# A change to a kernel

A Trainium2 kernel in raw Bass. Each change is traced through the code before it is run; then its result is given, and at the end why.

## The inputs

From the reference program:

~~~python
D_MODEL = 1024
BATCH = 1
SEQ = 128
DEPTH = 1
DEC_BATCH = 1
DEC_SEQ = 512
PAST_LEN = 128
GRID_W = 64
D_MIX = D_MODEL
GLA_HEADS = 4
GLA_WIDTH = D_MIX // 2
GLA_DV = GLA_WIDTH // GLA_HEADS
GLA_DK = GLA_DV // 2
GLA_LOWRANK = 16
GLA_GATE_NORM = 16.0
GLA_CHUNK = 64
SGU_WIDTH = D_MIX - GLA_WIDTH
SGU_GROUPS = 4
SGU_CH = SGU_WIDTH // SGU_GROUPS
SGU_CHUNK = 128
N_EXPERTS = 16
EC_CAPACITY_FACTOR = 2
D_EXPERT = 2048
EPS = 1e-6
QK_W = GLA_HEADS * GLA_DK
OFF_Q = 0
OFF_K = OFF_Q + QK_W
OFF_V = OFF_K + QK_W
OFF_G = OFF_V + GLA_WIDTH
OFF_AF = OFF_G + GLA_WIDTH
OFF_AB = OFF_AF + GLA_LOWRANK
OFF_U = OFF_AB + GLA_LOWRANK
OFF_SV = OFF_U + SGU_WIDTH
D_IN = OFF_SV + SGU_WIDTH
kernel_name = "hybrid_gla_sgu_ecmoe_diffusion_step"
_drawn_inputs = setup_inputs
def setup_inputs(seed: int = 0) -> dict:
    key = jax.random.key(seed)
    ks = jax.random.split(key, 32)
    f32 = jnp.float32
    nrm = lambda i, shape, s: jax.random.normal(ks[i], shape, f32) * s
    st_shape = (DEC_BATCH, DEPTH, GLA_HEADS, GLA_DK, GLA_DV)
    return {
        "x_prompt": nrm(0, (BATCH, SEQ, D_MODEL), 1.0),
        "x_sample": nrm(1, (DEC_BATCH, DEC_SEQ, D_MODEL), 1.0),
        "state_gla_fwd": nrm(2, st_shape, 0.5),
        "state_gla_bwd": nrm(3, st_shape, 0.5),
        "c": nrm(4, (DEC_BATCH, D_MODEL), 1.0),
        "c_ctx": nrm(5, (D_MODEL,), 1.0),
        "ada_w": nrm(6, (DEPTH, D_MODEL, 6 * D_MODEL), 0.5 * D_MODEL ** -0.5),
        "ada_b": nrm(7, (DEPTH, 6 * D_MODEL), 0.02),
        "norm1_w": 1.0 + nrm(8, (DEPTH, D_MODEL), 0.02),
        "w_in": nrm(9, (DEPTH, D_MODEL, D_IN), D_MODEL ** -0.5),
        "gla_wa2_f": nrm(10, (DEPTH, GLA_LOWRANK, QK_W), GLA_LOWRANK ** -0.5),
        "gla_ba_f": nrm(11, (DEPTH, QK_W), 0.1),
        "gla_wa2_b": nrm(12, (DEPTH, GLA_LOWRANK, QK_W), GLA_LOWRANK ** -0.5),
        "gla_ba_b": nrm(13, (DEPTH, QK_W), 0.1),
        "gla_norm_w": 1.0 + nrm(14, (DEPTH, GLA_DV), 0.02),
        "sgu_norm_w": 1.0 + nrm(15, (DEPTH, SGU_WIDTH), 0.02),
        "sgu_ws": nrm(16, (DEPTH, SGU_GROUPS, SGU_CHUNK, SGU_CHUNK), SGU_CHUNK ** -0.5),
        "sgu_bs": 1.0 + nrm(17, (DEPTH, SGU_GROUPS, SGU_CHUNK), 0.02),
        "w_out": nrm(18, (DEPTH, D_MIX, D_MODEL), D_MIX ** -0.5),
        "norm2_w": 1.0 + nrm(19, (DEPTH, D_MODEL), 0.02),
        "router_w": nrm(20, (DEPTH, D_MODEL, N_EXPERTS), D_MODEL ** -0.5),
        "exp_w1": nrm(21, (DEPTH, N_EXPERTS, D_MODEL, D_EXPERT), D_MODEL ** -0.5),
        "exp_w3": nrm(22, (DEPTH, N_EXPERTS, D_MODEL, D_EXPERT), D_MODEL ** -0.5),
        "exp_w2": nrm(23, (DEPTH, N_EXPERTS, D_EXPERT, D_MODEL), D_EXPERT ** -0.5),
        "final_norm_w": 1.0 + nrm(24, (D_MODEL,), 0.02),
    }
def setup_inputs(seed=0):
    import zlib
    import numpy as np
    out = dict(_drawn_inputs(seed))
    spreads = {}
    factors = {'state_gla_fwd': 8.0,
     'state_gla_bwd': 8.0,
     'gla_norm_w': 8.0,
     'sgu_norm_w': 8.0,
     'sgu_bs': 8.0,
     'norm2_w': 8.0,
     'final_norm_w': 2.873}
    for name, (base, spread) in spreads.items():
        noise = np.random.default_rng([zlib.crc32(name.encode()), seed]).standard_normal(out[name].shape)
        drawn = base * np.exp(spread * noise) if base else spread * noise
        out[name] = __import__('jax').numpy.asarray(drawn.astype(out[name].dtype))
    for name, factor in factors.items():
        out[name] = (out[name] * factor).astype(out[name].dtype)
    return out
~~~

## The kernel

This version passes the check below. Parts that the changes do not touch are left out, as marked.

~~~python
from contextlib import ExitStack
import numpy as np
import concourse.bass as bass
from concourse import mybir
ALU = mybir.AluOpType
ACT = mybir.ActivationFunctionType
F32 = mybir.dt.float32
I32 = mybir.dt.int32
U32 = mybir.dt.uint32
AX_X = mybir.AxisListType.X
P = 128
D = 1024
KT = D // P
SAMPLE, PROMPT = 512, 128
TILES = (SAMPLE + PROMPT) // P
ST = SAMPLE // P
TOK = SAMPLE + PROMPT
HEADS, DK, DV = 4, 64, 128
CH = 64
# ... lines 20 to 23 left out
GROUPS = 4
EXPERTS = 16
FE = 2048
CAP_S, CAP_P = 2 * SAMPLE // EXPERTS, 2 * PROMPT // EXPERTS
# ... lines 28 to 30 left out
LAST = EXPERTS - 1
COL_QK, COL_V, COL_G, COL_A, COL_U, COL_SV = 0, 512, 1024, 1536, 1568, 2080
BANKS = 8
ADA_ORDER = list(range(12))
PAIRS = KT // 2
CHUNK_F = 4096
RING = 6
TRUNK_RING = 3
ZERO_PRODUCTS = 2
V_C, V_CCTX, V_ADAB, V_N1, V_SGUW, V_BA, V_GLAW, V_ROWS = 0, 8, 16, 64, 72, 76, 80, 81
# ... lines 41 to 44 left out
def shape_constants():
# ... lines 46 to 58 left out
    token = np.arange(SAMPLE)[None, :]
    row_of = (token // GRID_W == np.arange(SAMPLE // GRID_W)[:, None]).astype(np.float32)
    col_of = (token[:, 0:P] % GRID_W == np.arange(GRID_W)[:, None]).astype(np.float32)
    return table, np.concatenate([emb(SAMPLE // GRID_W), row_of], axis=1), np.concatenate([emb(GRID_W), col_of], axis=1)
FRONT = {("cvec",): 1, ("posC",): 4, ("posR", 0): 5, ("posR", 1): 6, ("posR", 2): 7, ("posR", 3): 0, ("vec",): 1, ("adaF", 0): 1, ("adaG", 0): 6,
         ("xT", 0): 2, ("adaF", 1): 7, ("xT", 1): 3, ("adaG", 1): 6, ("xT", 2): 4, ("xT", 3): 5, ("qkS", 0): 1, ("qkS", 1): 2, ("qkS", 2): 0,
# ... lines 65 to 71 stand in the diff
    names = list(FRONT)
    names += [("qkP",), ("wsT",)]
    names += [("aS",), ("aP",)] + [("zS", h) for h in range(HEADS)] + [("zP",)]
# ... lines 75 to 81 stand in the diff
    for t in range(2, TILES + 1):
        if t < TILES:
            names += [("attF", t), ("attB", t)]
        names += [("o", t - 1)]
        if t == 2:
            names += [("mix", ST)]
        names += ([("logit", t - 4)] if t >= 4 else []) + [("out", t - 2, 0)]
        if t == 2:
            names += [("bias",)]
        names += [("mT", t - 1)]
        if t >= 3:
            names += [("hT", t - 3, 0), ("hT", t - 3, 1)]
        names += [("out", t - 2, 1)]
# ... lines 95 to 102 stand in the diff
        bank = FRONT.get(name, PLACED.get(name))
        if bank is None:
            bank, turn = turn % BANKS, turn + 1
# ... lines 106 to 108 left out
JOB, TRUNK_IN_BANK = job_numbers()
# ... lines 110 to 115 left out
PART = 32
PADDED = 3 * PART
PARTS = 3
EXPERT_CHUNKS = [(which, k2) for k2 in range(KT // 2) for which in range(2)]
ADA = [("ada", 512 * c) for c in range(12)]
EXTRA = ("first", "second")
TRUNK_CHUNKS = [(ADA[0], 0), (ADA[1], 1), (("in", COL_QK), 2), (ADA[2], "first"), (ADA[3], "second"), (ADA[4], 0), (("in", COL_V), 1),
                (ADA[5], 2), (("in", COL_G), 0), (ADA[6], 1), (ADA[7], 2), (ADA[8], 1), (("in", COL_U), 0), (("in", COL_SV), 2), (ADA[9], 1),
                (("out", 0), 0), (("out", 512), 1), (ADA[10], 2), (ADA[11], 2)]
CHUNK_OF = {c: n for n, (c, slot) in enumerate(TRUNK_CHUNKS)}
CHUNK_SLOT = [slot for c, slot in TRUNK_CHUNKS]
def loads_up_to(n):
    return CHUNK_SLOT[:n + 1].count(CHUNK_SLOT[n])
# ... lines 129 to 146 stand in the diff
    with ExitStack() as ctx:
        def sb(name, cols):
            return ctx.enter_context(nc.sbuf_tensor(name, [P, cols], F32))
        def sem(name):
            return ctx.enter_context(nc.semaphore(name))
        ring = sb("ring", RING * CHUNK_F)
        consts = sb("consts", 3 * P + TOK)
# ... lines 154 to 156 left out
        keep = consts[:, 3 * P:3 * P + TOK]
        logit_parts = consts[:, 3 * P + 512:3 * P + TOK]
        vecs = sb("vecs", 96)
        vecs2 = sb("vecs2", 3 * KT)[:].rearrange("p (i k) -> p i k", i=3)
        bias_two = sb("bias_two", EXPERTS)[0:2]
        x1_scale = sb("x1_scale", TILES)
# ... lines 163 to 171 left out
        x_rows = sb("x", TILES * D)
        x = x_rows[:].rearrange("p (t d) -> p t d", t=TILES)
        feat = sb("feat", TILES * D)
        hT = feat[:].rearrange("p (k n) -> p k n", k=KT)
        xn2 = feat[:].rearrange("p (t d) -> p t d", t=TILES)
        probs = sb("probs", TILES * EXPERTS)[:].rearrange("p (t e) -> p t e", t=TILES)
        stats = sb("stats", 160)
        logits = sb("logits", TILES * EXPERTS)[:].rearrange("p (t e) -> p t e", t=TILES)
        ones = sb("ones", 1)[:]
        chunk_decay = sb("chunk_decay", HEADS * CHUNKS)[:].rearrange("p (h n) -> p h n", h=HEADS)
        up = TRUNK_RING * CHUNK_F
# ... lines 183 to 192 left out
        both = sb("both", 15872)
# ... lines 194 to 213 left out
        sgu_sq = both[:, 13824:14336]
# ... lines 215 to 252 left out
        y = both[0:PADDED, 12800:13824]
        last_y_p = both[0:PART, 12800:13824]
# ... lines 255 to 260 stand in the diff
            return ada_rows[:, ADA_ORDER.index(c5) % 2, :]
        def gate2_sums(half, w):
            if half == 0:
                return feat[:, 4096 + 512 * w:4608 + 512 * w]
# ... lines 265 to 276 left out
        slot_loaded = [sem(f"slot_loaded{s}") for s in range(RING)]
        side_loaded = {m: sem(f"side_loaded_{name}") for m, name in SIDE.items()}
# ... lines 279 to 319 left out
        gathered = sem("gathered")
        gathered_p = sem("gathered_p")
# ... lines 322 to 350 left out
        xn_ready = sem("xn_ready")
        xn_prompt_ready = sem("xn_prompt_ready")
# ... lines 353 to 358 stand in the diff
        exp_cum = sem("exp_cum")
        exp_neg = sem("exp_neg")
# ... lines 361 to 370 left out
        s_ready = sem("s_ready")
# ... lines 372 to 377 left out
        x1_rs = sem("x1_rs")
        group_sum_ready = sem("group_sum_ready")
        xn2_ready = sem("xn2_ready")
        router_amp_ready = sem("router_amp_ready")
        max_ready = sem("max_ready")
        exp_ready = sem("exp_ready")
# ... lines 384 to 390 left out
        state_saved = sem("state_saved")
        def bank(n):
            return psum[:, n % BANKS, :]
        def wait_filled(eng, n):
            eng.wait_ge(psum_filled[n % BANKS], n // BANKS + 1)
        def wait_stored(eng, n):
            eng.wait_ge(psum_stored[n % BANKS], n // BANKS + 1)
        def wait_bank_free(pe, n):
            if n >= BANKS:
                wait_stored(pe, n - BANKS)
        def filled(ins, n):
            ins.then_inc(psum_filled[n % BANKS], 1)
        def stored(ins, n):
            ins.then_inc(psum_stored[n % BANKS], 1)
# ... lines 405 to 416 left out
        def chunk(slot):
            return ring[:, slot * CHUNK_F:(slot + 1) * CHUNK_F]
        def wait_trunk_chunk(pe, n):
            slot = CHUNK_SLOT[n]
            if slot in EXTRA:
                pe.wait_ge(extra_loaded[slot], 16)
# ... lines 423 to 429 stand in the diff
                return side[m]
            at = 0 if first else 1
            slot = place_of(m, at)
            if first:
                pe.wait_ge(slot_loaded[slot], 16 * (loads_before(m, at) + 1))
            else:
                per_expert = EXPERT_LOADS // RING
                pe.wait_ge(slot_loaded[slot], 16 * (loads_before(m, at) + 1 - per_expert) + expert * (16 * per_expert))
            return chunk(slot)
        def wait_trunk_chunk_read(sp, n):
            name, col = TRUNK_CHUNKS[n][0]
            if name == "ada" and col == 0:
                wait_filled(sp, JOB["adaF", 1])
            elif name == "ada" and col // 512 in SUMMED:
                sp.wait_ge(ada_step, 2 * KT * (col // 512 - 3))
            elif name == "ada" and col // 512 >= 10:
                sp.wait_ge(gate2_step, 2 * KT * (col // 512 - 9))
            elif name == "ada":
# ... lines 448 to 454 stand in the diff
        def wait_expert_chunk_read(sp, m, expert):
            back, m = (1, m + EXPERT_LOADS) if m < 0 else (0, m)
            when = expert - back
            if m < 6:
                sp.wait_ge(w13_read, m + 1 + when * 6)
            elif m < 8:
                wait_role_filled(sp, ("R1_2", "R3_2")[m - 6], when)
            elif m < 11:
                sp.wait_ge(w2_read, m - 7 + when * 3)
            else:
                wait_role_filled(sp, "Y_A", when)
# ... lines 466 to 468 left out
        in_k = w_in[0].rearrange("(k p) n -> p k n", p=P)
# ... lines 470 to 476 left out
        def _(sp):
# ... lines 478 to 483 left out
            for c, (piece, loaded) in enumerate(first_pieces):
                if c == 0:
                    for kt, owns in enumerate(((ada_first_loaded, ada_first_loaded), (ada_second_loaded, loaded))):
                        for half, own in enumerate(owns):
                            sp.dma_start(piece.rearrange("p (k s n) -> p k s n", k=KT, s=2)[:, :, half, P * kt:P * (kt + 1)],
                                         ada_k[:, :, D * half + P * kt:D * half + P * (kt + 1)]).then_inc(own, 16)
                for half, own in enumerate((ada_shift_loaded[c], loaded) if c > 0 else ()):
                    sp.dma_start(piece.rearrange("p (k s n) -> p k s n", k=KT, s=2)[:, :, half, :],
                                 ada_k[:, :, D * half + 256 * c:D * half + 256 * (c + 1)]).then_inc(own, 16)
                if c == 1:
                    sp.dma_start(x[:, ST, :], prompt_x).then_inc(x_loaded[ST], 16)
                sp.dma_start(qk_slot[:, 2 * c:2 * c + 2, :], in_k[:, 2 * c:2 * c + 2, COL_QK:COL_QK + 512])\
                    .then_inc(qk_pair_loaded[c] if c < PAIRS - 1 else slot_loaded[2], 16)
            def load_expert_chunk(m, expert, first=False):
                slot = place_of(m, 0 if first else 1)
                place, loaded = (side[m], side_loaded[m]) if first and m in SIDE else (chunk(slot), slot_loaded[slot])
                if m < 8:
                    which, k2 = EXPERT_CHUNKS[m]
                    src = (w1, w3)[which][0, bass.ds(expert, 1)].rearrange("a (p k) n -> p (a k) n", p=P)[:, 2 * k2:2 * k2 + 2, :]
                    dst = place.rearrange("p (k n) -> p k n", k=2)
                else:
                    src = w2[0, bass.ds(expert, 1)].rearrange("a (p k) n -> p (a k) n", p=P)[:, (m - 8) * 4:(m - 8) * 4 + 4, :]
                    dst = place.rearrange("p (k n) -> p k n", k=4)
                sp.dma_start(dst, src).then_inc(loaded, 16)
            for n, ((name, col), slot) in enumerate(TRUNK_CHUNKS):
                if n < 5:
                    continue
                if slot not in EXTRA and chunk_before(slot, n) is not None:
                    wait_trunk_chunk_read(sp, chunk_before(slot, n))
                src = {"ada": ada_k, "in": in_k, "out": out_k}[name][:, :, col:col + 512]
                sp.dma_start(chunk(slot).rearrange("p (k n) -> p k n", k=KT), src).then_inc(slot_loaded[slot], 16)
                if n == 5:
                    sp.dma_start(consts[:, P:], table[:, P:3 * P + TOK]).then_inc(consts_loaded, 16)
# ... lines 517 to 523 left out
                if n == 14:
                    sp.wait_ge(fin_ready, 1)
                    sp.dma_start(new_f[0, 0].rearrange("h d e -> d h e"), fin[0:DK, :, :]).then_inc(state_saved, 16)
# ... lines 527 to 553 stand in the diff
            for m in range(EXPERT_LOADS):
                if m == 9:
                    sp.wait_ge(acc_saved, 16 * (TILES + LAST))
                    for t in OUT_ORDER:
                        sp.dma_start(x[:, t, :], acc_dram[t * P:(t + 1) * P, :]).then_inc(acc_loaded[t], 16)
                wait_expert_chunk_read(sp, m - RING, LAST)
                load_expert_chunk(m, LAST)
# ... lines 561 to 566 left out
            sp.wait_ge(state_saved, 32)
            sp.wait_ge(last_saved, 32)
        @block.gpsimd
        def _(pool):
# ... lines 571 to 580 left out
            pool.dma_start(w_a, in_k[:, :, COL_A:COL_A + 2 * LOWRANK]).then_inc(wa_loaded, 16)
# ... lines 582 to 604 left out
            def gather(expert):
                for part in range(PARTS):
                    pool.indirect_dma_start(out=xq[:, part, :], out_offset=None, in_=xn2_dram.rearrange("t (a n) -> (t a) n", a=4),
                                            in_offset=bass.IndirectOffsetOnAxis(ap=slot_quarter[:, part, expert:expert + 1], axis=0))\
                        .then_inc(gathered, 16)
# ... lines 610 to 614 left out
                for w in range(2):
                    pool.dma_start(gate2_sums(half, w)[0:1, :], ada_b[:, lo:lo + 512]).then_inc(gate2_bias_loaded[half], 16)
            for t in range(2):
# ... lines 618 to 623 stand in the diff
            double_diagonal(2)
            for t in range(ST):
                save_rows(t)
                if t + 3 < TILES:
# ... lines 628 to 639 stand in the diff
            pool.indirect_dma_start(out=xe_rows_p, out_offset=None, in_=xn2_dram,
                                    in_offset=bass.IndirectOffsetOnAxis(ap=slot_first_p[0:CAP_P, 0:1], axis=0)).then_inc(gathered_p, 16)
# ... lines 642 to 646 left out
            for expert in range(LAST):
# ... lines 648 to 654 left out
            pool.wait_ge(acc_saved, 16 * (TILES + LAST))
# ... lines 656 to 674 left out
        def _(pe):
            def ada_product(c5, steps=range(2)):
                if c5 < PAIRS:
                    pe.wait_ge(ada_shift_loaded[c5], 16)
                w = wait_trunk_chunk(pe, CHUNK_OF["ada", 512 * c5])
# ... lines 680 to 688 left out
            def ada_first_product(half):
                pe.wait_ge(ada_first_loaded, 32)
                if half == 1:
                    pe.wait_ge(ada_second_loaded, 16)
                    wait_trunk_chunk(pe, CHUNK_OF["ada", 0])
# ... lines 694 to 726 left out
            def project(name, col, tiles=range(TILES)):
                w = wait_trunk_chunk(pe, CHUNK_OF["in", col])
# ... lines 729 to 799 left out
            wait_trunk_chunk(pe, CHUNK_OF["in", COL_QK])
# ... lines 801 to 887 left out
            def attention(t):
# ... lines 889 to 891 left out
                for hd in range(HEADS):
                    for d, n in enumerate(jobs):
                        rows = slice(d * DK, (d + 1) * DK)
                        for half in range(2):
                            own = slice((2 * t + half) * CH, (2 * t + half + 1) * CH)
# ... lines 897 to 933 left out
            def gate_channels(gr):
                w = wait_trunk_chunk(pe, CHUNK_OF["in", COL_U])
                n = JOB["uS", gr]
                wait_bank_free(pe, n)
                for kt in range(KT):
# ... lines 939 to 950 stand in the diff
            sum_rows(8)
# ... lines 952 to 958 stand in the diff
            attention(1)
            wait_stored(pe, JOB["wsT",])
            project("sv", COL_SV, [0])
            sum_rows(9)
            project("sv", COL_SV, [1])
# ... lines 964 to 966 left out
            for t in range(2, TILES):
                project("sv", COL_SV, [t])
                mix_channels(t - 1)
            def spare_products(name, at, count):
                wait_bank_free(pe, JOB[(name,) + at])
                for i in range(count):
                    nc.tensor.matmul(bank(JOB[(name,) + at])[:, 0:3 * P], ident, consts[:, 0:3 * P], start=True, stop=True)
            def mix_turn(t):
                pe.wait_ge(o_ready, t + 1)
                n = JOB["mT", t]
# ... lines 977 to 980 left out
            def mix_out(t, half, behind=None, steps=range(KT)):
                w = wait_trunk_chunk(pe, CHUNK_OF["out", 512 * half])
# ... lines 983 to 990 stand in the diff
                    if behind is not None and kt == behind[0]:
                        behind[1]()
                if steps[-1] == KT - 1:
                    filled(mm, n)
            def by_row(rows):
                return rows.rearrange("p (m k) -> p k m", k=KT)
            def route_turn(t):
                pe.wait_ge(x1_ready, t + 1)
                for half in range(2):
                    n = JOB["hT", t, half]
                    wait_bank_free(pe, n)
                    for j in range(4):
                        kt = 4 * half + j
                        mm = nc.tensor.transpose(bank(n)[:, j * P:(j + 1) * P], by_row(x[:, t, :])[:, kt, :], ident)
                    filled(mm, n)
            def route_parts(t):
                n = JOB["lgT", t]
                wait_bank_free(pe, n)
                wait_stored(pe, JOB["hT", t, 0])
                wait_stored(pe, JOB["hT", t, 1])
                for i in range(2):
                    for gr in range(4):
                        kt = 4 * i + gr
                        mm = nc.tensor.matmul(bank(n)[gr * PART:(gr + 1) * PART, 0:P], router_amp[:, kt].rearrange("p w e -> p (w e)"), h2T[:, kt, :],
                                              start=(i == 0), stop=(i == 1))
                filled(mm, n)
            def route_sum(t):
                w = 0 if t < ST else 1
                n = JOB["logit", t]
                wait_bank_free(pe, n)
                wait_stored(pe, JOB["lgT", t])
                filled(nc.tensor.matmul(bank(n)[:, 0:EXPERTS], logit_parts, group_sum[:, w * EXPERTS:(w + 1) * EXPERTS], start=True, stop=True), n)
# ... lines 1023 to 1040 left out
            for t in range(2, TILES + 1):
# ... lines 1042 to 1054 left out
                mix_out(t - 2, 1)
# ... lines 1056 to 1058 left out
                if t >= 3:
                    route_parts(t - 3)
            gate2_products()
            route_turn(ST - 1)
            route_sum(ST - 2)
            mix_out(ST, 0, steps=range(0, 1))
# ... lines 1065 to 1071 stand in the diff
            for t in range(2):
                three = probs[:, t:t + 3, :].rearrange("p t e -> p (t e)")
                mm = nc.tensor.transpose(bank(n)[0:PART + EXPERTS, t * P:(t + 1) * P], three, ident)
            filled(mm, n)
            def sample_slots():
                pe.wait_ge(top_rows_ready, 1)
# ... lines 1078 to 1089 stand in the diff
                wait_bank_free(pe, n)
                for j in range(4):
                    kt = 4 * half + j
# ... lines 1093 to 1096 left out
            wait_stored(pe, JOB["XS", 0])
            def prompt_probs():
# ... lines 1099 to 1102 left out
            def all_slots():
# ... lines 1104 to 1109 left out
            def prompt_rows():
                pe.wait_ge(gathered_p, 16)
# ... lines 1112 to 1117 left out
            def expert_products(expert, first=False, last=False):
                def up(which, part, kt, w):
# ... lines 1120 to 1128 left out
                def up_chunk(which, k2):
                    return wait_expert_chunk(pe, EXPERT_CHUNKS.index((which, k2)), expert, first).rearrange("p (k n) -> p k n", k=2)
# ... lines 1131 to 1148 left out
                def down_chunk(i):
                    return wait_expert_chunk(pe, 8 + i, expert, first).rearrange("p (k n) -> p k n", k=4)
# ... lines 1151 to 1159 stand in the diff
                        w = up_chunk(which, k2)
                        for kt in (2 * k2, 2 * k2 + 1):
                            for r in (0, 1):
                                up(which, r, kt, w)
                            for work in behind.get((k2, which, kt % 2), ()):
# ... lines 1165 to 1210 left out
            wait_role_stored(pe, "R1_0", LAST)
# ... lines 1212 to 1214 left out
        def _(act):
            steps = [0]
            def link(ins):
                steps[0] += 1
                ins.then_inc(act_step, 1)
                act.wait_ge(act_step, steps[0])
# ... lines 1221 to 1306 left out
            nc.scalar.activation(z, cum, ACT.Exp, scale=1.0 / GATE_NORM).then_inc(exp_cum, 1)
            act.wait_ge(rem_ready, 1)
            nc.scalar.activation(rem, rem, ACT.Exp, scale=1.0 / GATE_NORM).then_inc(exp_rem, 1)
            act.wait_ge(exp_cum, 1)
            nc.scalar.activation(cum, cum, ACT.Exp, scale=-1.0 / GATE_NORM).then_inc(exp_neg, 1)
# ... lines 1312 to 1337 left out
            wait_filled(act, JOB["g1",])
            for gr in range(GROUPS):
                n = JOB["uS", gr]
                wait_filled(act, n)
                stored(nc.scalar.activation(s[:, 0:ST, gr * P:(gr + 1) * P], bank(n).rearrange("p (t n) -> p t n", t=ST),
                                            ACT.Gelu_apprx_tanh), n)
                if gr == 0:
                    n = JOB["g1",]
                    wait_filled(act, n)
                    for w in range(2):
                        for half in range(2):
                            at = PART * (2 * w + half)
# ... lines 1350 to 1358 stand in the diff
                if t >= 2:
                    wait_filled(act, JOB["out", t - 2, 1])
                stored(nc.scalar.activation(mixT[:, t % 2, :, :], bank(n).rearrange("p (k n) -> p k n", k=4), ACT.Identity,
                                            bias=0.0, scale=vecs[:, V_GLAW:V_GLAW + 1]), n)
            def square(t):
                act.wait_ge(x1_ready, t + 1)
                nc.scalar.activation(xn2[:, t, :], x[:, t, :], ACT.Square, accum_out=stats[:, 96:97]).then_inc(x1_squared, 1)
            def root(t):
                act.wait_ge(x1_recip, t + 1)
                nc.scalar.activation(x1_scale[:, t:t + 1], stats[:, 97:98], ACT.Sqrt).then_inc(x1_rs, 1)
            def scale_rows(t):
                act.wait_ge(x1_rs, t + 1)
                nc.scalar.activation(xn2[:, t, :], x[:, t, :], ACT.Copy, scale=x1_scale[:, t:t + 1]).then_inc(xn2_ready, 1)
            def o_store(t):
                n = JOB["o", t]
                wait_filled(act, n)
                if t >= 3:
                    wait_filled(act, JOB["mT", t - 2])
# ... lines 1377 to 1379 left out
            def h2_store(t):
                n = JOB["hT", t, 0]
                wait_filled(act, n)
                if t > 0:
                    wait_filled(act, JOB["lgT", t - 1])
                stored(nc.scalar.copy(h2T[:, 0:4, :], bank(n).rearrange("p (k n) -> p k n", k=4)), n)
            for t in range(TILES):
                n = JOB["sv", t]
                wait_filled(act, n)
                stored(nc.scalar.activation(s_vn(t), bank(n), ACT.Gelu_apprx_tanh), n)
                act.wait_ge(sgu_recip, t + 1)
# ... lines 1391 to 1396 stand in the diff
                mix_store(t - 1)
                if t >= 3:
                    h2_store(t - 3)
                square(t - 2)
                if t < TILES:
                    root(t - 2)
                    scale_rows(t - 2)
            h2_store(ST - 1)
            root(ST - 1)
            nc.scalar.activation(stats[:, 157:158], x1_scale[:, 0:1], ACT.Exp)
# ... lines 1407 to 1412 stand in the diff
            wait_filled(act, JOB["out", ST - 1, 1])
            act.wait_ge(state_saved, 32)
            for half in range(2):
                own = slice(2 * half * PART, (2 * half + 1) * PART)
                for to in (2 * half, 2 * half + 1):
                    nc.scalar.copy(gate2_s[PART * to:PART * (to + 1)], bank(n)[own])
                own = slice((2 * half + 1) * PART, (2 * half + 2) * PART)
# ... lines 1420 to 1432 stand in the diff
            for j in range(4):
                kt = 4 + j
# ... lines 1435 to 1440 stand in the diff
                    wait_role_filled(act, role, expert)
                    if r == 2:
# ... lines 1443 to 1447 left out
            with act.Fori(1, LAST) as expert:
                expert_work(expert)
            expert_work(LAST)
# ... lines 1451 to 1464 left out
        def _(dve):
            steps = [0]
            def link(ins):
                steps[0] += 1
                ins.then_inc(vec_step, 1)
                dve.wait_ge(vec_step, steps[0])
# ... lines 1471 to 1495 left out
            def sum_ada(c5):
                chunk_n = CHUNK_OF["ada", 512 * c5]
                slot = CHUNK_SLOT[chunk_n]
                dve.wait_ge(slot_loaded[slot], 16 * loads_up_to(chunk_n))
# ... lines 1500 to 1504 left out
                if c5 in (8, 9):
                    wait_filled(dve, JOB["sum", 6 if c5 == 8 else 8])
                first = 2 * KT * (c5 - 4)
# ... lines 1508 to 1518 left out
            def store_sum(c5):
                base, i = (SHIFT2, 1) if c5 < 8 else (SCALE2, 2)
                own, other = (slice(64 * half, 64 * half + 64) for half in (c5 % 2, 1 - c5 % 2))
# ... lines 1522 to 1527 left out
                nc.vector.tensor_copy(mod[own, base:base + KT, 1], sum_turned[other, :, 0]).then_inc(sum_moved, 1)
# ... lines 1529 to 1648 left out
            def mask(t):
                for name, m in (("attF", mask_f), ("attB", mask_b)):
# ... lines 1651 to 1656 left out
                    for half in range(2):
                        own = slice(half * CH, (half + 1) * CH)
# ... lines 1659 to 1675 left out
            def mix_store(t):
                n = JOB["mix", t]
# ... lines 1678 to 1686 stand in the diff
            def second_amps():
                link(nc.vector.scalar_tensor_tensor(amp2, mod[:, SCALE2:SCALE2 + KT, :], 1.0,
# ... lines 1689 to 1694 left out
            for t in range(TILES):
                wait_stored(dve, JOB["sv", t])
                sv = s_vn(t)
# ... lines 1698 to 1714 left out
            def residual(t, half):
                w = 0 if t < ST else 1
                n = JOB["out", t, half]
                cols = slice(half * 512, (half + 1) * 512)
                wait_filled(dve, n)
                stored(nc.vector.tensor_tensor(out_tmp[:, half, :], bank(n), gate1_rows[:, w, cols], ALU.mult), n)
                wait_stored(dve, n)
                ins = nc.vector.tensor_tensor(x[:, t, cols], x[:, t, cols], out_tmp[:, half, :], ALU.add)
                if half == 0:
                    return
                ins.then_inc(x1_ready, 1)
# ... lines 1726 to 1728 left out
            def store_route(t):
                n = JOB["hT", t, 1]
                wait_filled(dve, n)
                if t > 0:
                    wait_filled(dve, JOB["lgT", t - 1])
                stored(nc.vector.tensor_copy(h2T[:, 4:8, :], bank(n).rearrange("p (k n) -> p k n", k=4)), n)
            def store_logit_parts(t):
                n = JOB["lgT", t]
                wait_filled(dve, n)
                if t > 0:
                    wait_filled(dve, JOB["logit", t - 1])
# ... lines 1740 to 1746 left out
            def sum_gate2(half, first, end):
                chunk_n = CHUNK_OF["ada", 512 * (10 + half)]
                slot = CHUNK_SLOT[chunk_n]
                if first == 0:
                    dve.wait_ge(slot_loaded[slot], 16 * loads_up_to(chunk_n))
# ... lines 1752 to 1763 left out
            for t in range(2, TILES + 1):
# ... lines 1765 to 1769 left out
                if t == 2:
                    mix_store(ST)
                    wait_stored(dve, JOB["g1",])
# ... lines 1773 to 1793 left out
            def softmax(lo, hi):
# ... lines 1795 to 1798 left out
                nc.vector.tensor_tensor(part, part, top[:, :, None].to_broadcast([P, n, EXPERTS]), ALU.subtract).then_inc(max_ready, 1)
                dve.wait_ge(exp_ready, 1 if lo == 0 else 2)
# ... lines 1801 to 1829 left out
            wait_stored(dve, JOB["logit", ST - 1])
# ... lines 1831 to 1835 left out
            nc.vector.tensor_scalar(top_rows[:, 0, 0:CAP_S], top_at[half_rows, CAP_S - 1::-1], float(SAMPLE // 2), None, ALU.add)
# ... lines 1837 to 1839 left out
            n = JOB["slotsS",]
            wait_filled(dve, n)
            stored(nc.vector.tensor_copy(slot_first_s, bank(n)[:, 0:EXPERTS]), n)
            wait_stored(dve, n)
# ... lines 1844 to 1850 stand in the diff
                first, end = parts[0][0].start, parts[-1][0].stop
                src = src[:, 0:4 * (end - first)].rearrange("p (k n) -> p k n", k=4)
                for slots, w in parts:
                    shape = [P, 4, slots.stop - slots.start]
                    ins = nc.vector.tensor_tensor(xe[:, kt, slots], src[:, :, slots.start - first:slots.stop - first],
                                                  amp2[:, kt, w:w + 1].to_broadcast(shape), ALU.mult)
                own(ins)
# ... lines 1858 to 1862 left out
            def sample_rows():
                n = JOB["XS", 0]
# ... lines 1865 to 1870 stand in the diff
            store_logits(ST)
            wait_stored(dve, JOB["logit", ST])
# ... lines 1873 to 1875 left out
            for i in (0, 4):
                to = CAP_S if i == 0 else 0
                ins = nc.vector.tensor_scalar(top_rows[:, i, to:to + CAP_P], top_at[0:EXPERTS, CAP_S:SLOTS], float(SAMPLE), None, ALU.add)
# ... lines 1879 to 1935 left out
            def finish_sample_rows():
                wait_role_filled(dve, "Y_A", LAST)
                ins = nc.vector.scalar_tensor_tensor(last_out, role_bank("Y_A"), prob_now[:, 0:1], gate2_s, ALU.mult, ALU.mult)
                role_stored(ins, "Y_A")
                wait_role_stored(dve, "Y_A", LAST)
# ... lines 1941 to 1947 left out
            def expert_work(expert, last=False):
# ... lines 1949 to 1966 left out
                else:
                    dve.wait_ge(gathered, 16 + 48 + expert * 48)
# ... lines 1969 to 1990 left out
                for half in range(2):
                    rows, cols = slice(PART * half, PART * (half + 1)), slice(512 * half, 512 * (half + 1))
# ... lines 1993 to 2000 left out
                for half in range(2):
                    rows, cols = slice(CAP_S * half, CAP_S * (half + 1)), slice(512 * half, 512 * (half + 1))
# ... lines 2003 to 2031 left out
~~~

## The check

Each version is built for the chip and then run in the instruction-level simulator with its race detector on. The run must end, and the outputs must be finite and agree with the reference within bounds. A version can fail by a data race, a semaphore race, a deadlock, NaN or inf, wrong values, a read of memory that it has not written, or a refusal by the build. The simulator fills memory that was never written with NaN and refuses most reads of bytes that still belong to an earlier tile.

## Change 1, to the kernel above

~~~diff
--- before.py
+++ after.py
@@ -65,7 +65,7 @@
          ("qkS", 3): 3, ("adaR", 1): 6, ("adaT", 1): 7, ("xT", 4): 4, ("xT", 5): 5, ("adaR", 2): 6, ("adaT", 2): 7, ("xTp", 0): 6,
          ("xTp", 1): 7, ("xT", 6): 4, ("xT", 7): 5, ("adaR", 3): 6, ("adaT", 3): 7}
 SUMMED = range(4, 10)
-PLACED = {("hT", ST - 1, 0): 1, ("hT", ST - 1, 1): 2, ("logit", ST - 2): 7, ("lgT", ST - 1): 4, ("logit", ST - 1): 5, ("pS",): 2, ("out", ST, 0): 0, ("out", ST, 1): 1,
+PLACED = {("hT", ST - 1, 0): 1, ("hT", ST - 1, 1): 2, ("logit", ST - 2): 7, ("lgT", ST - 1): 4, ("logit", ST - 1): 5, ("pS",): 2, ("uP",): 3, ("out", ST, 0): 0, ("out", ST, 1): 1,
           ("slotsS",): 7, ("g2",): 6, ("hT", ST, 0): 5, ("hT", ST, 1): 4, ("lgT", ST): 7, ("XS", 0): 2, ("XS", 1): 6, ("logit", ST): 5,
           ("pP",): 5, ("slots",): 5, ("XP",): 6}
 def job_numbers():
@@ -75,7 +75,7 @@
     names += [("v", t) for t in range(TILES)]
     names += [("g", t) for t in range(TILES)] + [("sum", 6)]
     names += [("kd", 0), ("kd", 1), ("sum", 7)] + [("kd", t) for t in range(2, TILES)] + [("ds", n) for n in range(CHUNKS)]
-    names += [("uS", 0), ("sum", 8)] + [("g1",)] + [("uS", gr) for gr in range(1, GROUPS)] + [("uP",)]
+    names += [("uS", 0), ("sum", 8)] + [("g1",)] + [("uS", gr) for gr in range(1, GROUPS)]
     names += [(name, t) for t in range(2) for name in ("attF", "attB")]
     names += [("sv", 0), ("sum", 9), ("sv", 1), ("mix", 0), ("o", 0)] + [(name, t - i) for t in range(2, TILES) for i, name in enumerate(("sv", "mix"))]
     names += [("bias_two",), ("mT", 0)]
@@ -95,8 +95,8 @@
         if t >= 3:
             names += [("lgT", t - 3)]
     names += [("g2",), ("hT", ST - 1, 0), ("hT", ST - 1, 1), ("logit", ST - 2), ("lgT", ST - 1), ("logit", ST - 1)]
-    names += [("out", ST, 0), ("pS",), ("slotsS",), ("out", ST, 1)]
-    names += [("hT", ST, 0), ("hT", ST, 1), ("XS", 0), ("XS", 1), ("lgT", ST), ("logit", ST)]
+    names += [("out", ST, 0), ("out", ST, 1), ("pS",), ("uP",), ("slotsS",)]
+    names += [("XS", 0), ("XS", 1), ("hT", ST, 0), ("hT", ST, 1), ("lgT", ST), ("logit", ST)]
     names += [("pP",), ("slots",), ("XP",)]
     numbers, in_bank, turn = {}, [0] * BANKS, 4
     for name in names:
@@ -129,18 +129,19 @@
 def chunk_before(slot, n):
     before = [i for i in range(n) if CHUNK_SLOT[i] == slot]
     return before[-1] if before else None
-EXPERT_SLOT = [3, 4, 5, 2, 0, 1]
+EXPERT_SLOT = [4, 2, 3, 5, 0, 1]
 EXPERT_LOADS = 12
-SIDE = {6: "x_rows", 7: "xn2_rows"}
-FIRST_ORDER = [0, 1, 2, 3, 4, 6, 5, 7, 8, 9, 10, 11]
+PROMPT_U_SLOT = 3
+SIDE = {4: "x_rows", 5: "xn2_rows"}
+FIRST_ORDER = [0, 1, 4, 2, 3, 5, 6, 7, 8, 9, 10, 11]
 def place_of(m, expert):
-    turn = m if expert == 0 and m < RING else m - len(SIDE) if expert == 0 else m + EXPERT_LOADS - len(SIDE)
+    turn = m + EXPERT_LOADS - len(SIDE) if expert > 0 else m - sum(i < m for i in SIDE)
     return EXPERT_SLOT[turn % RING]
 def loads_before(m, expert):
     slot = place_of(m, expert)
     first = [place_of(i, 0) for i in range(EXPERT_LOADS) if i not in SIDE and (expert > 0 or i < m)]
     own = [place_of(i, 1) for i in range(m)] if expert > 0 else []
-    return CHUNK_SLOT.count(slot) + first.count(slot) + own.count(slot)
+    return CHUNK_SLOT.count(slot) + (slot == PROMPT_U_SLOT) + first.count(slot) + own.count(slot)
 def trunk_kernel(nc, x_prompt, x_sample, s0_f, s0_b, c, c_ctx, ada_w, ada_b, norm1_w, w_in, wa2_f, ba_f,
                  wa2_b, ba_b, gla_norm_w, sgu_norm_w, sgu_ws, sgu_bs, w_out, norm2_w, router_w, w1, w3, w2,
                  final_norm_w, table, pos_row, pos_col, y_prompt, y_sample, new_f, new_b):
@@ -255,6 +256,8 @@
         slot_half = both[:, 7842:7858].bitcast(U32)
         y_out = feat[:].rearrange("p (t d) -> p t d", t=TILES)
         y_pair = both[0:2 * PART, 14848:15872].rearrange("p (i n) -> p i n", i=2)
+        prompt_h = (ring[:, up + 11648:up + 12160].rearrange("p (k n) -> p k n", k=4), both[:, 14336:14848].rearrange("p (k n) -> p k n", k=4))
+        u_late = both[:, 8192:8704]
         def o_rows(t):
             return o_first if t == 0 else o_tok[:, t % 2, :]
         def ada_rows_of(c5):
@@ -353,6 +356,7 @@
         mod_ready = sem("mod_ready")
         hp_act = sem("hp_act")
         hp_dve = sem("hp_dve")
+        prompt_h_kept = sem("prompt_h_kept")
         z_ln = sem("z_ln")
         cum_ready = sem("cum_ready")
         rem_ready = sem("rem_ready")
@@ -423,7 +427,7 @@
                 return extra[slot].rearrange("p (k n) -> p k n", k=KT)
             pe.wait_ge(slot_loaded[slot], 16 * loads_up_to(n))
             return chunk(slot).rearrange("p (k n) -> p k n", k=KT)
-        side = {6: x_rows[:, 0:CHUNK_F], 7: feat[:, 0:CHUNK_F]}
+        side = {4: x_rows[:, 0:CHUNK_F], 5: feat[:, 0:CHUNK_F]}
         def wait_expert_chunk(pe, m, expert, first=False):
             if first and m in SIDE:
                 pe.wait_ge(side_loaded[m], 16)
@@ -448,7 +452,7 @@
                 wait_filled(sp, JOB["adaR", col // 512])
             elif name == "in":
                 last = {COL_QK: ("qkP",), COL_V: ("v", TILES - 1), COL_G: ("g", TILES - 1),
-                        COL_U: ("uP",), COL_SV: ("sv", TILES - 1)}[col]
+                        COL_U: ("uS", GROUPS - 1), COL_SV: ("sv", TILES - 1)}[col]
                 wait_filled(sp, JOB[last])
             else:
                 wait_filled(sp, JOB["out", TILES - 1, col // 512])
@@ -527,27 +531,26 @@
                     sp.dma_start(new_b[0, 0].rearrange("h d e -> d h e"), fin[DK:P, :, :]).then_inc(state_saved, 16)
             wait_filled(sp, JOB["o", TILES - 1])
             sp.wait_ge(o_ready, TILES)
+            sp.dma_start(chunk(PROMPT_U_SLOT).rearrange("p (k n) -> p k n", k=KT), in_k[:, :, COL_U:COL_U + 512])\
+                .then_inc(slot_loaded[PROMPT_U_SLOT], 16)
             for m in FIRST_ORDER:
-                if m == 6:
+                if m in (1, 6, 7):
+                    wait_trunk_chunk_read(sp, chunk_before(place_of(m, 0), len(TRUNK_CHUNKS)))
+                elif m == 2:
+                    sp.wait_ge(gathered, 16)
+                    wait_filled(sp, JOB["uP",])
+                elif m == 4:
                     sp.wait_ge(acc_saved, 16 * ST)
                     sp.wait_ge(xn2_ready, ST)
                     wait_filled(sp, JOB["hT", ST - 1, 1])
-                elif m == 7:
+                elif m == 5:
                     sp.wait_ge(xn2_saved, 16 * ST)
                 elif m >= 8:
                     wait_expert_chunk_read(sp, m - 8, 0)
-                elif m >= 3:
-                    wait_trunk_chunk_read(sp, chunk_before(EXPERT_SLOT[m], len(TRUNK_CHUNKS)))
-                if m == 8:
-                    sp.wait_ge(gathered, 16)
+                if m == 7:
+                    sp.wait_ge(gathered_p, 16)
                 load_expert_chunk(m, 0, first=True)
-            for m in range(EXPERT_LOADS):
-                if m < 2:
-                    wait_expert_chunk_read(sp, m + 4, 0)
-                else:
-                    wait_expert_chunk_read(sp, m - RING, 1)
-                load_expert_chunk(m, 1)
-            with sp.Fori(2, LAST) as expert:
+            with sp.Fori(1, LAST) as expert:
                 for m in range(EXPERT_LOADS):
                     wait_expert_chunk_read(sp, m - RING, expert)
                     load_expert_chunk(m, expert)
@@ -618,6 +621,7 @@
                 double_diagonal(t)
             pool.wait_ge(o_ready, 1)
             wait_filled(pool, JOB["sv", TILES - 1])
+            pool.wait_ge(prompt_h_kept, 2)
             clear_gate2(0)
             wait_filled(pool, JOB["mT", 0])
             clear_gate2(1)
@@ -628,12 +632,16 @@
                     double_diagonal(t + 3)
             wait_filled(pool, JOB["o", ST])
             nc.gpsimd.memset(xe[:, :, SLOTS:PADDED], 0.0).then_inc(xe_zeroed, 1)
+            wait_stored(pool, JOB["mix", ST])
+            wait_stored(pool, JOB["uP",])
+            nc.gpsimd.tensor_tensor(s[:, ST, :], s[:, ST, :], u_late, ALU.mult).then_inc(s_ready, 1)
             pool.wait_ge(xn2_saved, 16 * ST)
             pool.wait_ge(acc_saved, 16 * ST)
             wait_stored(pool, JOB["slotsS",])
             pool.indirect_dma_start(out=xe_rows[0:CAP_S, :], out_offset=None, in_=xn2_dram[0:SAMPLE, :],
                                     in_offset=bass.IndirectOffsetOnAxis(ap=slot_first_s[0:CAP_S, 0:1], axis=0)).then_inc(gathered, 16)
             save_rows(ST)
+            pool.wait_ge(s_ready, TILES)
             pool.dma_start(final_w, final_norm_w.rearrange("(a n) -> a n", a=1).to_broadcast([P, D])).then_inc(final_loaded, 16)
             pool.wait_ge(xn2_saved, 16 * TILES)
             pool.wait_ge(slots_ready, 2)
@@ -939,12 +947,14 @@
                     mm = nc.tensor.matmul(bank(n), w[:, kt, gr * P:(gr + 1) * P], hT[:, kt, 0:SAMPLE], start=(kt == 0), stop=(kt == KT - 1))
                 filled(mm, n)
             def gate_channels_prompt():
-                w = wait_trunk_chunk(pe, CHUNK_OF["in", COL_U])
+                pe.wait_ge(slot_loaded[PROMPT_U_SLOT], 16 * (CHUNK_SLOT.count(PROMPT_U_SLOT) + 1))
+                pe.wait_ge(prompt_h_kept, 2)
+                w = chunk(PROMPT_U_SLOT).rearrange("p (k n) -> p k n", k=KT)
                 n = JOB["uP",]
                 wait_bank_free(pe, n)
                 for gr in range(GROUPS):
                     for kt in range(KT):
-                        mm = nc.tensor.matmul(bank(n)[:, gr * P:(gr + 1) * P], w[:, kt, gr * P:(gr + 1) * P], hT[:, kt, SAMPLE:TOK],
+                        mm = nc.tensor.matmul(bank(n)[:, gr * P:(gr + 1) * P], w[:, kt, gr * P:(gr + 1) * P], prompt_h[kt // 4][:, kt % 4, :],
                                               start=(kt == 0), stop=(kt == KT - 1))
                 filled(mm, n)
             gate_channels(0)
@@ -952,7 +962,6 @@
             gate1_products()
             for gr in range(1, GROUPS):
                 gate_channels(gr)
-            gate_channels_prompt()
             pe.wait_ge(qe_ready, 1)
             pe.wait_ge(ke_ready, 1)
             attention(0)
@@ -983,8 +992,9 @@
                 n = JOB["out", t, half]
                 if steps[0] == 0:
                     wait_stored(pe, JOB["mT", t])
+                    wait_bank_free(pe, n)
+                if HEADS in steps:
                     pe.wait_ge(s_ready, t + 1)
-                    wait_bank_free(pe, n)
                 for kt in steps:
                     mix = mixT[:, t % 2, kt, :] if kt < HEADS else s[:, t, (kt - HEADS) * P:(kt - HEADS + 1) * P]
                     mm = nc.tensor.matmul(bank(n), mix, w[:, kt, :], start=(kt == 0), stop=(kt == KT - 1))
@@ -1065,7 +1075,8 @@
             route_parts(ST - 1)
             mix_out(ST, 0, steps=range(1, 2))
             route_sum(ST - 1)
-            mix_out(ST, 0, steps=range(2, 5))
+            mix_out(ST, 0, steps=range(2, HEADS))
+            mix_out(ST, 1, steps=range(0, 1))
             pe.wait_ge(probs_ready, 1)
             n = JOB["pS",]
             wait_bank_free(pe, n)
@@ -1078,12 +1089,12 @@
                 n = JOB["slotsS",]
                 wait_bank_free(pe, n)
                 filled(nc.tensor.transpose(bank(n)[:, 0:EXPERTS], top_rows[:, 0, :], ident[0:EXPERTS, 0:EXPERTS]), n)
-            mix_out(ST, 0, steps=range(5, KT))
-            mix_out(ST, 1)
-            spare_products("hT", (ST, 0), 2)
+            gate_channels_prompt()
+            mix_out(ST, 1, steps=range(1, HEADS))
+            mix_out(ST, 0, steps=range(HEADS, HEADS + 2))
             sample_slots()
-            spare_products("lgT", (ST,), 4)
-            route_turn(ST)
+            mix_out(ST, 0, steps=range(HEADS + 2, KT))
+            mix_out(ST, 1, steps=range(HEADS, KT))
             pe.wait_ge(gathered, 16)
             for half in range(2):
                 n = JOB["XS", half]
@@ -1151,9 +1162,9 @@
                 if not first:
                     pe.wait_ge(xe_ready, expert)
                 if first:
-                    behind = {(0, 0, 0): [lambda: route_parts(ST)], (0, 0, 1): [lambda: route_sum(ST)], (0, 1, 0): [prompt_probs],
-                              (1, 0, 1): [all_slots], (2, 0, 0): [prompt_rows]}
-                    ahead = EXPERT_CHUNKS[:5]
+                    behind = {(0, 0, 0): [lambda: route_turn(ST)], (0, 0, 1): [lambda: route_parts(ST)], (0, 1, 0): [lambda: route_sum(ST)],
+                              (0, 1, 1): [prompt_probs], (1, 1, 0): [all_slots], (2, 1, 0): [prompt_rows]}
+                    ahead = EXPERT_CHUNKS[:6]
                     for which, k2 in ahead:
                         if k2 == 2:
                             wait_stored(pe, JOB["XS", 1])
@@ -1350,9 +1361,6 @@
                             for to in range(0, P, PART):
                                 ins = nc.scalar.copy(gate1_rows[to:to + PART, w, half * 512:(half + 1) * 512], bank(n)[at:at + PART])
                     stored(ins, n)
-            n = JOB["uP",]
-            wait_filled(act, n)
-            stored(nc.scalar.activation(s[:, ST, :], bank(n), ACT.Gelu_apprx_tanh), n)
             def mix_store(t):
                 n = JOB["mT", t]
                 wait_filled(act, n)
@@ -1391,6 +1399,10 @@
                 nc.scalar.activation(stats[:, 84:88], stats[:, 80:84], ACT.Sqrt).then_inc(sgu_rs, 1)
                 if t == 1:
                     o_store(0)
+                if t == 3:
+                    act.wait_ge(state_saved, 32)
+                    for half in range(2):
+                        nc.scalar.copy(prompt_h[half], hT[:, 4 * half:4 * half + 4, SAMPLE:TOK]).then_inc(prompt_h_kept, 1)
             mix_store(0)
             for t in range(2, TILES + 1):
                 o_store(t - 1)
@@ -1407,6 +1419,11 @@
             act.wait_ge(max_ready, 1)
             nc.scalar.activation(logits[:, 0:ST], logits[:, 0:ST], ACT.Exp).then_inc(exp_ready, 1)
             scale_rows(ST - 1)
+            nc.scalar.activation(stats[:, 125:126], x1_scale[:, 0:1], ACT.Gelu_apprx_tanh)
+            n = JOB["uP",]
+            wait_filled(act, n)
+            wait_filled(act, JOB["mT", ST - 1])
+            stored(nc.scalar.activation(u_late, bank(n), ACT.Gelu_apprx_tanh), n)
             nc.scalar.activation(stats[:, 126:127], x1_scale[:, 0:1], ACT.Sqrt)
             n = JOB["g2",]
             wait_filled(act, n)
@@ -1420,13 +1437,6 @@
                 for to in (half, half + 2):
                     ins = nc.scalar.copy(gate2_p[PART * to:PART * (to + 1)], bank(n)[own])
             stored(ins, n)
-            square(ST)
-            h2_store(ST)
-            root(ST)
-            scale_rows(ST)
-            nc.scalar.activation(stats[:, 127:128], x1_scale[:, 0:1], ACT.Exp)
-            act.wait_ge(max_ready, 2)
-            nc.scalar.activation(logits[:, ST:TILES], logits[:, ST:TILES], ACT.Exp).then_inc(exp_ready, 1)
             act.wait_ge(router_amp_ready, 1)
             n = JOB["XS", 1]
             wait_filled(act, n)
@@ -1435,6 +1445,13 @@
                 ins = nc.scalar.activation(xe[:, kt, 0:CAP_S], bank(n)[:, j * CAP_S:(j + 1) * CAP_S], ACT.Identity,
                                            bias=mod[:, SHIFT2 + kt, 0:1], scale=amp2[:, kt, 0:1])
             stored(ins, n)
+            square(ST)
+            h2_store(ST)
+            root(ST)
+            scale_rows(ST)
+            nc.scalar.activation(stats[:, 127:128], x1_scale[:, 0:1], ACT.Exp)
+            act.wait_ge(max_ready, 2)
+            nc.scalar.activation(logits[:, ST:TILES], logits[:, ST:TILES], ACT.Exp).then_inc(exp_ready, 1)
             def expert_work(expert):
                 def silu(r):
                     role = f"R1_{r}"
@@ -1678,9 +1695,12 @@
                 wait_filled(dve, n)
                 for gr in range(GROUPS):
                     cols = slice(gr * P, (gr + 1) * P)
-                    ins = nc.vector.scalar_tensor_tensor(sgu_sq[:, cols], bank(n)[:, cols], vecs[:, V_SGUW + gr:V_SGUW + gr + 1],
+                    to = sgu_sq if t < ST else s[:, ST, :]
+                    ins = nc.vector.scalar_tensor_tensor(to[:, cols], bank(n)[:, cols], vecs[:, V_SGUW + gr:V_SGUW + gr + 1],
                                                          sgu_b[:, cols], ALU.mult, ALU.add)
                 stored(ins, n)
+                if t == ST:
+                    return
                 wait_stored(dve, n)
                 nc.vector.tensor_tensor(s[:, t, :], s[:, t, :], sgu_sq, ALU.mult).then_inc(s_ready, 1)
                 dve.wait_ge(s_ready, t + 1)
@@ -1844,7 +1864,6 @@
             nc.vector.tensor_tensor(top_rows[:, 1, 0:CAP_S], own_val, half_val, ALU.max).then_inc(slots_ready, 1)
             nc.vector.tensor_tensor(top_rows[:, 1, CAP_S:P], own_val, half_val, ALU.max)
             residual(ST, 0)
-            residual(ST, 1)
             xe_parts = ((slice(0, CAP_S), 0), (slice(CAP_S, SLOTS), 1))
             def modulate(src, half, own, parts=xe_parts):
                 kt = slice(4 * half, 4 * half + 4)
@@ -1865,6 +1884,7 @@
                 wait_filled(dve, n)
                 stored(modulate(bank(n), 0, link, xe_parts[:1]), n)
             sample_rows()
+            residual(ST, 1)
             store_route(ST)
             x1_mean(ST)
             store_logit_parts(ST)
~~~

### Trace

1. The hunks, in order.
- `PLACED` puts `("uP",)` in bank 3. `uP` leaves the early names. The tail becomes `out4,0`, `out4,1`, `pS`, `uP`, `slotsS`, `XS0`, `XS1`, `hT4`.
- `EXPERT_SLOT`, `SIDE`, `FIRST_ORDER`, `place_of` and `loads_before` change.
- New: `prompt_h` (ring 23936:24448 and `both` 14336:14848), `u_late` (`both` 8192:8704), semaphore `prompt_h_kept`.
- SP: the U chunk is read once `uS3` is filled. U is reloaded into slot 3, the first expert's waits change, and expert 1 joins the `Fori`.
- Pool: wait on `prompt_h_kept`, a multiply into `s[:, ST, :]`, a wait on `s_ready`.
- PE: `uP` moves late, `mix_out` is split, `route_turn(ST)` goes behind the expert products, `ahead` is 6.
- ACT: the `uP` store moves, hT copies are added, `XS1` goes before `square(ST)`.
- DVE: `mix_store(ST)` writes `s`, and `residual(ST, 1)` follows `sample_rows`.

2. Banks. Does dropping `uP` from the rotation leave a placed job behind an unreleased one? Taking 10 for `CHUNKS` (640/64), 94 names rotate from bank 4. The last eight are o4 in bank 2, logit1 in 3, out3,0 in 4, mT4 in 5, hT2,0 in 6, hT2,1 in 7, out3,1 in 0, lgT2 in 1. Then g2 (6) follows hT2,0, hT3,0 (1) follows lgT2, and hT3,1 (2) follows o4. logit2 (7) follows hT2,1, lgT3 (4) follows out3,0, and logit3 (5) follows mT4. out4,0 (0) follows out3,1, out4,1 (1) follows hT3,0, pS (2) follows hT3,1, and uP (3) follows logit1. Each predecessor's store needs only earlier PE work; for instance `store_logit_parts(2)` waits for logit1 filled. The late ones also chain: slotsS after logit2, XS0 after pS, XS1 after g2, hT4,0 after logit3, lgT4 after slotsS, XP after XS1. Names agree with PE order in every bank.

3. Two accumulations are now open at once, `out4,0` and `out4,1`, with pS and uP between. Does one clear the other? The Trainium skill's PSUM page says a first matmul clears written-bits only in its own 2 KiB bank. The banks are 0, 1, 2 and 3, so both sums survive. The four groups in uP run one after another in disjoint columns.

4. `mix_out` steps. For half 0: 0, 1, 2–3, 4–5, 6–7. For half 1: 0, 1–3, 4–7. `start` is at kt 0 and `stop` and `filled` at kt 7, once each. `if HEADS in steps:` is true for `range(4,6)`, `range(4,8)` and the default `range(KT)`, so each first read of `s` has its wait.

5. Expert slots, first pass. `m - sum(i < m for i in SIDE)` gives m0→4, m1→2, m2→3, m3→5, m6→0, m7→1, m8→4, m9→2, m10→3, m11→5. `wait_expert_chunk_read(sp, m - 8, 0)` for m8..m11 names m0..m3, the earlier tenants. m1 waits for ada11 (`gate2_step` 32), m6 for out0, m7 for out512: the last trunk tenants of slots 2, 0 and 1.

6. Expert 1, with turn m+10, gives 0,1,4,2,3,5 and again. `m - RING` for m=0 gives tenant 6 of expert 0, in slot 0; m=2 gives tenant 8, slot 4; m=5 gives tenant 11, slot 5. All match, so `Fori(1, LAST)` is right without the unrolled pass.

7. Load counts. Slot 3 has no trunk loads; U makes 16, which PE waits for. m2 expects 16·(1+0+1)=32 and m10 48. Expert 1, m4 has loads_before 0+1+2=3, so the wait is 16·(3+1−2)+32=64, the fourth load. Slot 0, m0: five trunk loads and one first load, 16·(6+1−2)+32=112, the seventh. Exact.

8. Does slot 5's m3 load overwrite `prompt_h[0]` (ring 20480:24576 holds it)? In `FIRST_ORDER` m2 precedes m3, and m2 executes `wait_filled(sp, JOB["uP",])`. The same wait protects U in slot 3 from m2. Slot 4's m0 does not touch either.

9. Side loads. m4 over x tiles 0–3 keeps the three waits of the old m6, and m5 over feat 0:4096 keeps `xn2_saved` 64. `xn2[:, ST]` sits at 4096:5120, outside. hT is no longer read by then, since PE uses the copies.

10. hT itself: could it be overwritten before ACT copies it? Columns 512:640 of k=7 end at feat 5120. `clear_gate2(0)` covers 4096:5120 and now follows `prompt_h_kept` 2. ACT's `square(0)` comes later on the same queue, behind its wait for `x1_ready` 1, which DVE raises only after PE has waited for ACT's mT0 store, itself behind the copies. PE also waits for 2 before uP. ACT's view of hT is ordered by the sv fills.

11. ACT at t=3 waits `state_saved` 32. Can that stall forever? Both state stores lie in SP's `n == 14` block, reached before chunk 14 (ada9) feeds `sum_rows(9)` between sv 0 and sv 1. `fin_ready`'s producer is left out. No printed line makes it need a later ACT step. What `fin`, `u_late` and the two `prompt_h` places alias is left out too. The copies wait for the saved state, the u store waits for mT3, and Pool waits for `s_ready` before `final_w`; these fit the new tenants.

12. The prompt gate. DVE writes `s[:, ST, :]` from mix4, then `stored`. Pool waits for both stores and multiplies SBUF operands only, legal for GpSimd under the PSUM rule of the Trainium skill. `s_ready`: DVE reaches 4 and waits for it before mix4, then Pool makes 5. Increment order is fixed, so no wait is met by the wrong one. The early `return` skips only the DVE multiply and its wait.

13. Cycles in the tail. ACT: exp, `scale_rows(3)`, u store, gate2, XS1, `square(4)`. uP needs pS, pS needs `probs_ready`, which needs the earlier `exp_ready`. Pool's multiply needs uP stored; out4,0 needs `s_ready` 5. The gather needs slotsS stored, which DVE does before `residual(4,0)`. XS0 needs the gather; `residual(4,1)` then gives x1 for `route_turn(4)` inside the first expert products. SP's m2 needs gather and uP, neither needing chunks. m7 needs `gathered_p`, which follows `all_slots` at chunk 3 (already loaded). `prompt_rows` sits at chunk 5, also loaded. No cycle.

14. `router_amp_ready` is now needed sooner by ACT, but `router_amp` is used in `route_parts(0)`, long before. `xe` is written by ACT in columns 0:64 and by the memset only from `SLOTS`, disjoint.

15. Weighing. No printed line gives a fault on any schedule. The riskiest new access is `prompt_h[0]` in slot 5, closed by m2's `wait_filled(sp, JOB["uP",])`; the leftover risk is the hidden aliasing of `u_late` and `prompt_h`, which would show as a data race. The forecast is a pass.

Verdict before the run: it passes the check (chance of passing: 79 in 100).

### Result

The version passed the check. It also gave the right result on a Trainium2 chip.

## Why change 1 passed

A near version failed with a data race:

~~~text
RaceCondition: Single-core race (core 0)
READ(feat) without proper synchronization with prior op WRITE(feat) which is Activation instruction #171, but this READ is only synchronized with Activation instructions through #170.
Prior Instruction I-3074 : ACT Activation wait:S[x1_rs]>=4 out=[dt.float32@feat_set+3072:[[5120, 128], [1, 1024]]] in=[dt.float32@x_set+3072:[[5120, 128], [1, 1024]], 0, dt.float32@x1_scale_set+3:[[5, 128], [1, 1]], 0] func=ActivationFunctionType.Copy  update:S[xn2_ready]++1
[cut]
~~~

From that version to this one (the hunks that bear on the fault; 2 others are left out):

~~~diff
--- before.py
+++ after.py
@@ -257,4 +257,5 @@
         y_out = feat[:].rearrange("p (t d) -> p t d", t=TILES)
         y_pair = both[0:2 * PART, 14848:15872].rearrange("p (i n) -> p i n", i=2)
+        prompt_h = (ring[:, up + 11648:up + 12160].rearrange("p (k n) -> p k n", k=4), both[:, 14336:14848].rearrange("p (k n) -> p k n", k=4))
         u_late = both[:, 8192:8704]
         def o_rows(t):
@@ -356,4 +357,5 @@
         hp_act = sem("hp_act")
         hp_dve = sem("hp_dve")
+        prompt_h_kept = sem("prompt_h_kept")
         z_ln = sem("z_ln")
         cum_ready = sem("cum_ready")
@@ -620,4 +622,5 @@
             pool.wait_ge(o_ready, 1)
             wait_filled(pool, JOB["sv", TILES - 1])
+            pool.wait_ge(prompt_h_kept, 2)
             clear_gate2(0)
             wait_filled(pool, JOB["mT", 0])
@@ -946,4 +949,5 @@
             def gate_channels_prompt():
                 pe.wait_ge(slot_loaded[PROMPT_U_SLOT], 16 * (CHUNK_SLOT.count(PROMPT_U_SLOT) + 1))
+                pe.wait_ge(prompt_h_kept, 2)
                 w = chunk(PROMPT_U_SLOT).rearrange("p (k n) -> p k n", k=KT)
                 n = JOB["uP",]
@@ -951,5 +955,5 @@
                 for gr in range(GROUPS):
                     for kt in range(KT):
-                        mm = nc.tensor.matmul(bank(n)[:, gr * P:(gr + 1) * P], w[:, kt, gr * P:(gr + 1) * P], hT[:, kt, SAMPLE:TOK],
+                        mm = nc.tensor.matmul(bank(n)[:, gr * P:(gr + 1) * P], w[:, kt, gr * P:(gr + 1) * P], prompt_h[kt // 4][:, kt % 4, :],
                                               start=(kt == 0), stop=(kt == KT - 1))
                 filled(mm, n)
@@ -1396,4 +1400,8 @@
                 if t == 1:
                     o_store(0)
+                if t == 3:
+                    act.wait_ge(state_saved, 32)
+                    for half in range(2):
+                        nc.scalar.copy(prompt_h[half], hT[:, 4 * half:4 * half + 4, SAMPLE:TOK]).then_inc(prompt_h_kept, 1)
             mix_store(0)
             for t in range(2, TILES + 1):
~~~

The change moves the prompt's U product to the tail of the kernel, past the life of its input. `hT` and `xn2` are two views of `feat`. The prompt columns of `hT` lie at 640·k+512 to 640·k+640. ACT's `square(t)` and `scale_rows(t)` write feat 1024·t to 1024·t+1024.

The version that passed copies the prompt columns into `prompt_h` at `t == 3`. On ACT's queue that is ahead of `square(0)`. PE waits `pe.wait_ge(prompt_h_kept, 2)` and multiplies `prompt_h[kt // 4][:, kt % 4, :]`. Pool waits for the same count before `clear_gate2(0)`.

The near version multiplied `hT[:, kt, SAMPLE:TOK]` late. Its message names the write: wait `x1_rs` >= 4, out feat+3072, 1024 wide, which is `scale_rows(3)`. That range covers the prompt pieces of k=4 (3072:3200) and k=5 (3712:3840). The message does not name the reader; it is likely the `uP` matmul, synchronized with ACT only through #170, one short of #171.

By the code, `square(0)` had by then overwritten the k=0 piece (512:640), so the near version's prompt gate would likely also be wrong in value on a chip (not run). The rule comes from the code and the message; the Trainium skill's architecture page adds that unsynced access by independent engines is a real hazard.

The trace in hindsight. The forecast was right. Step 10 decided it: the copies precede `square(0)` on ACT's queue and are known complete by its wait for `x1_ready` 1, Pool's clear waits for them, and PE reads only the copies. Step 15 ranked `prompt_h[0]` in slot 5 as riskiest; the near run points at `feat`.

Step 11 is unsupported in "reached before chunk 14 (ada9) feeds": the block stands after chunk 14's `dma_start`, and no printed line orders that feeding behind it. Step 12 is false in "skips only the DVE multiply and its wait": the `return` skips two waits, `wait_stored(dve, n)` before the multiply and `dve.wait_ge(s_ready, t + 1)` after it. Step 13 is false in "neither needing chunks": `uP` waits on `slot_loaded[PROMPT_U_SLOT]`, the U chunk issued before the `FIRST_ORDER` loop.

Step 2's 94 names recount correctly with 10 for `CHUNKS`, which is left out. Step 11's `fin_ready` producer and aliasing rested on left-out lines; the result settles that this run has no race or hang there.

To carry over. When a product is moved later, list every view of its input's buffer and check that each later writer is ordered behind the moved read, or that a copy is taken, and waited for, before the first such writer, or that the input is loaded again elsewhere and that load waited for, as U is here.
